# A change to a kernel

A Trainium2 kernel in raw Bass. Each change is traced through the code before it is run; then its result is given, and at the end why.

## The inputs

From the reference program:

~~~python
D_MODEL = 1024
BATCH = 1
SEQ = 128
DEPTH = 2
DEC_BATCH = 1
DEC_SEQ = 512
PAST_LEN = 128
GRID_W = 64
HEAD_DIM = 64
GQA_HEADS = 8
GQA_KV_HEADS = 2
GQA_GROUP = GQA_HEADS // GQA_KV_HEADS
GLA_HEADS = 4
GLA_DK = 64
GLA_DV = 128
GLA_RANK = 16
GLA_TAU = 16.0
GLA_CHUNK = 64
DIFF_HEADS = 4
DIFF_DV = 2 * HEAD_DIM
N_BRANCH = 3
BRANCH_W = 512
FFN_HIDDEN = ((8 * D_MODEL + 3 * 256 - 1) // (3 * 256)) * 256
ROPE_THETA = 10000.0
Q_BLOCK = 128
EPS = 1e-6
SPLIT_SIZES = (
    GQA_HEADS * HEAD_DIM, GQA_KV_HEADS * HEAD_DIM, GQA_KV_HEADS * HEAD_DIM,
    GLA_HEADS * GLA_DK, GLA_HEADS * GLA_DK, GLA_HEADS * GLA_DV, 2 * GLA_RANK, GLA_HEADS * GLA_DV,
    DIFF_HEADS * 2 * HEAD_DIM, DIFF_HEADS * 2 * HEAD_DIM, DIFF_HEADS * DIFF_DV,
    N_BRANCH * D_MODEL,
)
N_IN = sum(SPLIT_SIZES)
kernel_name = 'hybrid_diffusion_gqa_gla_diffattn_step'
~~~

The reference program's inputs, by name, type and shape:

~~~text
x_prompt: float32 [1, 128, 1024]
x_sample: float32 [1, 512, 1024]
c: float32 [1, 1024]
cache_gqa_k: float32 [1, 2, 128, 2, 64]
cache_gqa_v: float32 [1, 2, 128, 2, 64]
state_gla: float32 [1, 2, 2, 4, 64, 128]
cache_diff_k: float32 [1, 2, 128, 4, 2, 64]
cache_diff_v: float32 [1, 2, 128, 4, 128]
c_ctx: float32 [1024]
w_mod: float32 [2, 1024, 6144]
b_mod: float32 [2, 6144]
norm1: float32 [2, 1024]
norm2: float32 [2, 1024]
w_in: float32 [2, 1024, 6944]
gqa_q_norm: float32 [2, 64]
gqa_k_norm: float32 [2, 64]
gla_alpha_up: float32 [2, 2, 16, 256]
gla_alpha_bias: float32 [2, 2, 256]
gla_out_norm: float32 [2, 128]
diff_q_norm: float32 [2, 64]
diff_k_norm: float32 [2, 64]
diff_lambda: float32 [2, 4, 64]
diff_sub_norm: float32 [2, 128]
w_branch: float32 [2, 3, 512, 1024]
w_out: float32 [2, 1024, 1024]
w_ffn_in: float32 [2, 1024, 5632]
w_ffn_out: float32 [2, 2816, 1024]
~~~

## The kernel

This version passes the check below. Parts that the changes do not touch are left out, as marked.

~~~python
import math
from contextlib import ExitStack, contextmanager
import numpy as np
import concourse.bass as bass
from concourse import mybir
F32 = mybir.dt.float32
F32R = mybir.dt.float32r
I32 = mybir.dt.int32
ACT = mybir.ActivationFunctionType
ALU = mybir.AluOpType
AX = mybir.AxisListType
ds = bass.ds
P = 128
D = 1024
KT = D // P
DEPTH = 2
SEQ, DEC, PAST = 128, 512, 128
TT = (SEQ + DEC) // P
# ... lines 19 to 24 stand in the diff
RANK = 16
TAU = 16.0
CH = 64
NCH = T // CH
# ... lines 29 to 32 left out
W256 = 256
# ... lines 34 to 36 left out
K_ID, K_ONE, K_LAM = 0, 128, 258
# ... lines 38 to 44 left out
        self.sem, self.base, self.local = sem, 0, 0
    def step(self, ins, by=1):
        ins.then_inc(self.sem, by)
        self.local += by
        return self.sem, self.base + self.local
# ... lines 50 to 65 left out
    step = buf.ap[-1][0]
# ... lines 67 to 73 left out
class Stages:
    def __init__(self, nc, ctx):
        self.nc, self.ctx, self.sems = nc, ctx, {}
        at = self.at
# ... lines 78 to 85 left out
        def place(name, shape):
            t = at(name, shape, small[0])
            small[0] += -(-4 * int(np.prod(shape[1:])) // 32) * 32
            return t
        self.cst = place("cst", [P, K_COLS])
# ... lines 91 to 93 left out
        self.mod = place("mod", [P, 48, 2])
        self.aff = place("aff", [P, 2, KT, 2])
        self.nw = place("nw", [P, DEPTH, 2, KT])
        self.nlam = place("nlam", [P, DEPTH, 4])
# ... lines 98 to 100 left out
        self.sml = place("sml", [P, 160])
# ... lines 102 to 106 left out
        self.mrow = at("mrow", [P, 4, 512], 77824 + 8192)
# ... lines 108 to 138 left out
        self.g_sq = place("g_sq", [P, 2, P])
        self.rq = at("rq", [P, 8, TT, P], x1)
        self.glr = at("glr", [P, TT, BW], x1 + 20480)
        self.kv = at("kv", [P, 11, TT + 1, P], x0)
        a = x0 + 33792
        self.r_sq = at("r_sq", [P, 2 * T], a)
        self.r_t = at("r_t", [P, 2 * T], a + 5120)
        self.r_c = at("r_c", [P, 4, TT, HD], a + 10240)
# ... lines 147 to 157 stand in the diff
        self.gate = at("gate", [P, 2, T], x1 + 20480)
        self.gy = at("gy", [P, 2, T], x1 + 25600)
        n = x1 + 10240
        self.n_x = at("n_x", [P, 4, T], n)
        self.n_sq = at("n_sq", [P, 3, T], n + 10240)
        self.n_st = place("n_st", [P, 16])
        self.gH = at("gH", [P, 12, T], x0, F32R)
        self.gL = at("gL", [P, 12, T], x0 + 30720, F32R)
# ... lines 166 to 168 left out
        self.ps = ctx.enter_context(nc.psum_tensor("ps", [P, 8, 512], F32))
    def at(self, name, shape, offset, dt=F32):
        return self.nc.alloc_sbuf_tensor_at(name, shape, dt, offset=16512 + offset)
    def sem(self, name):
        if name not in self.sems:
            self.sems[name] = self.ctx.enter_context(self.nc.semaphore(name))
        return self.sems[name]
# ... lines 176 to 184 left out
def halves(ap):
    return ap.rearrange("p (h c) -> p h c", h=2)
def high_part(nc, m, act, slot, loaded, used=None):
# ... lines 188 to 207 left out
def next_low(engine, m, eng, nxt, to=None):
# ... lines 209 to 211 left out
def took_loads(sp, m, by=16):
    for slot in range(2):
# ... lines 214 to 216 left out
def load_out(sp, m, w, L, s, k0, nk, cols, slot, sem):
    src = w[ds(L, 1), k0 * P:(k0 + nk) * P, ds(s * cols, cols)].rearrange("a (k p) c -> p (a k) c", p=P)
# ... lines 219 to 231 left out
def transposed_tile(nc, m, slot, col, cols, nk, aH, aL, k0, pair, ks=None):
# ... lines 233 to 253 left out
def mod_slab(nc, pe, m, s, loaded, bank, at=None):
    pe.wait_ge(m.sem(f"mod_loaded{s % 4}"), 16 * loaded)
    return mod_groups(nc, m, m.modw[s % 4], bank, (s % 2) * W256 if at is None else at)
# ... lines 257 to 264 left out
def turn_mod(nc, m, n, bank, at=0):
    for t in range(n):
        last = nc.tensor.matmul(m.ps[:, bank, at + 2 * t:at + 2 * t + 2], m.mrow[:, t // 4, (t % 4) * P:(t % 4 + 1) * P],
                                m.sel[:, :], start=True, stop=True)
    return last
def add_mod_bias(nc, m, L, bank, t, n, at=0):
# ... lines 271 to 273 left out
def affine(nc, m, dve, order, L, n):
    first = (8, 32)[n]
    done = order.step(nc.vector.tensor_scalar(m.aff[:, n, :, :], m.mod[:, first:first + KT, :], 1.0, None, ALU.add))
# ... lines 277 to 281 left out
        last = nc.tensor.matmul(m.ps[:, bank + col // 512, col % 512:col % 512 + P],
                                m.n_st[:, 5 + n:6 + n].broadcast_to([P, P]), m.cst[:, K_ID:K_ID + P],
                                start=True, stop=True)
# ... lines 285 to 287 left out
        ins = engine.tensor_scalar(seg, seg, m.aff[:, which, k, c:c + 1], m.mod[:, (0, 24)[which] + k, c:c + 1],
                                   ALU.mult, ALU.add)
    return ins
def gla(nc, m, d, L, nxt):
    units = [(hp, dr) for hp in range(2) for dr in range(2)]
    def ds_at(idx, rows=slice(0, P)):
        tt, half = idx // 2, idx % 2
# ... lines 295 to 301 left out
                        sp.wait_ge(m.sem("slab_used"), 4 * u - 3 + j)
                    load_mod(sp, m, d, L, 8 + 4 * u + j)
                if u:
                    sp.wait_ge(m.sem("o_done"), 5 * u)
# ... lines 306 to 348 left out
                act.wait_ge(m.sem("slab_used"), 4 * u + 4)
# ... lines 350 to 379 left out
                    mod_slab(nc, pe, m, j, u + 1, 4 + j // 2).then_inc(m.sem("slab_used"), 1)
# ... lines 381 to 385 left out
                def scores(tt):
                    a = 5 * u + tt
                    if a >= 1:
                        pe.wait_ge(m.sem("a_masked"), a)
                    for hh in range(2):
                        h = slice(64 * hh, 64 * hh + 64)
                        last = nc.tensor.matmul(m.ps[:, 6 + hh, 0:P], tok(m.g_ki[h, :], tt),
                                                tok(m.g_qd[h, :], tt), start=True, stop=True)
                    last.then_inc(m.sem("a_done"), 1)
# ... lines 395 to 398 left out
                    pe.wait_ge(m.sem("mod_copied"), u)
# ... lines 400 to 422 left out
                    last.then_inc(m.sem("o_done"), 1)
                mod_slab(nc, pe, m, 3, u + 1, 5).then_inc(m.sem("slab_used"), 1)
# ... lines 425 to 436 left out
            def inverse(hp):
                return order.step(nc.vector.reciprocal(m.g_st[:, 40 + 10 * hp:50 + 10 * hp],
                                                       m.g_st[:, 20 + 10 * hp:30 + 10 * hp]))
# ... lines 440 to 477 left out
                    dve.wait_ge(m.sem("o_done"), 5 * u)
# ... lines 479 to 508 left out
                        dve.wait_ge(m.sem("o_done"), a - 1)
# ... lines 510 to 515 left out
                add_mod_bias(nc, m, L, 2, 16 + 8 * u, 8).then_inc(m.sem("mod_copied"), 1)
# ... lines 517 to 530 left out
                    dve.wait_ge(m.sem("o_done"), a + 1)
# ... lines 532 to 538 left out
            dve.wait_ge(m.sem("mod_copied"), 4)
# ... lines 540 to 546 left out
def project_attention(nc, m, d, L):
# ... lines 548 to 550 left out
    def place(s):
        if s < 4:
            return m.rq[:, 2 * s:2 * s + 2, :, :]
        b = {4: 8, 5: 0, 6: 2, 7: 4, 8: 6}[s]
        return m.kv[:, b:b + 2, 0:TT, :]
# ... lines 556 to 564 left out
    with m.block() as block:
# ... lines 566 to 595 left out
        def _(act):
# ... lines 597 to 608 left out
            def high(s):
# ... lines 610 to 612 left out
            for s in range(n):
# ... lines 614 to 622 left out
                            act.wait_ge(m.sem("turned"), turn + 1)
# ... lines 624 to 630 left out
                if s in normed:
# ... lines 632 to 637 left out
                                         ).then_inc(m.sem("squares"), 1)
# ... lines 639 to 641 left out
                    nc.scalar.activation(m.r_st[:, 1, 0:10 * nb], m.r_st[:, 0, 0:10 * nb], ACT.Sqrt, scale=1.0 / HD,
                                         bias=m.cst[:, K_LAM + 4:K_LAM + 5]).then_inc(m.sem("head_std"), 1)
                    q += 1
        @block.vector
        def _(dve):
# ... lines 647 to 649 left out
            for s, (_, kind) in enumerate(slabs):
# ... lines 651 to 656 left out
                dve.wait_ge(m.sem("squares"), q + 1)
# ... lines 658 to 664 left out
                marks = []
# ... lines 666 to 682 left out
                for b in range(nb):
                    xb = x[:, b, :, :].rearrange("p t (g u f) -> p (t g) u f", u=2, f=16)
                    tb = m.r_t[:, b * T:(b + 1) * T].rearrange("p (g u f) -> p g u f", u=2, f=16)[:, :, ::-1, :]
                    ins = nc.vector.tensor_tensor(xb, xb, tb, ALU.add)
                    if s == 4 or b == 0:
                        done = order.step(ins)
                if s == 4:
                    dve.wait_ge(*done)
                    for h in range(2):
                        ins = nc.vector.tensor_copy(m.kv[:, 10, 0:TT, (1 - h) * HD:(2 - h) * HD],
# ... lines 693 to 697 left out
        def _(pe):
            turn = 0
            for s in range(n):
                pe.wait_ge(m.sem("low_ready"), s + 1)
                for tt in range(TT):
# ... lines 703 to 706 left out
                    for after, buf, b, tiles, _ in turns[s]:
                        if after == tt:
                            pe.wait_ge(m.sem("normed"), s - 1)
                            if tiles > TT:
                                pe.wait_ge(m.sem("caches"), 6 * 16)
# ... lines 712 to 745 stand in the diff
            if more:
                for j in range(8):
                    if j >= 4:
                        sp.wait_ge(m.sem("slab_used"), j - 3)
                    load_mod(sp, m, d, L + 1, j)
            for j in range(2):
                next_load(sp, m, nxt, j, *(("slab_used", 8) if more else ()))
# ... lines 753 to 970 stand in the diff
                dve.wait_ge(*done)
                order.step(affine(nc, m, dve, order, L + 1, 0))
def merge(nc, m, d, L, nxt):
    rows = [m.rq[:, b, :, :] for b in range(4)] + \
           [m.glr[:, :, b * P:(b + 1) * P] for b in range(4)] + [m.rq[:, 4 + b, :, :] for b in range(4)]
    pairs = KT // 2
    with m.block() as block:
        @block.sync
        def _(sp):
            took_loads(sp, m)
            def loads(dp, first=0):
                for i in range(first, 3):
                    for kind in range(2):
                        sp.wait_ge(m.sem("low_ready"), dp * 6 + 2 * i + kind + 1)
                        load_merge(sp, m, d, L, dp, i, kind, m.sem(f"slab_loaded{kind}"))
# ... lines 986 to 992 left out
        def _(act):
            act.sem_inc(m.sem("gates_ready"), 2)
            act.sem_inc(m.sem("high_ready"), 1)
            nc.scalar.activation(m.sml[:, 20:40], m.sml[:, 0:20], ACT.Sqrt, scale=1.0 / P,
                                 bias=m.cst[:, K_LAM + 4:K_LAM + 5]).then_inc(m.sem("o_std"), 1)
            def high(dp, s):
                slot = s % 2
                act.wait_ge(m.sem(f"slab_loaded{slot}"), dp * 48 + 16 * (s // 2 + 1))
                act.wait_ge(m.sem("tile_done"), dp * 12 + 2 * s + 2)
# ... lines 1002 to 1008 stand in the diff
                if t == 8:
                    high(0, 1)
            def split(ks):
                for k in ks:
                    act.wait_ge(m.sem("mixed"), 4 * (k // 2 + 1))
                    nc.scalar.activation(m.hH[:, k, :], m.mix[:, k, :], ACT.Copy).then_inc(m.sem("mix_high"), 1)
            def round_(dp, first, last):
# ... lines 1016 to 1034 left out
        def _(dve):
            order = Signal(m.sem("dve_order"))
            dve.sem_inc(m.sem("low_ready"), 3)
            dve.sem_inc(m.sem("gated"), 2)
# ... lines 1039 to 1041 left out
            def low(dp, s):
                slot = s % 2
                n = SLAB if slot == 0 else 1024
                dve.wait_ge(m.sem("high_ready"), dp * 6 + s + 1)
                nc.vector.tensor_tensor(m.wL[:, slot, 0:n], m.raw[:, slot, 0:n], m.wH[:, slot, 0:n].bitcast(F32),
                                        ALU.subtract).then_inc(m.sem("low_ready"), 1)
# ... lines 1048 to 1055 stand in the diff
                    nc.vector.tensor_tensor(o, o, inv, ALU.mult).then_inc(m.sem("o_normed"), 1)
                if t == 8:
                    low(0, 1)
            def split(ks):
# ... lines 1060 to 1063 left out
            def round_(dp, first, last):
                for i in range(3):
# ... lines 1066 to 1072 left out
                    for c in range(2):
# ... lines 1074 to 1077 left out
                        nc.vector.tensor_tensor(halves(y), halves(m.gate[:, c, :]), m.ps[:, 4 + 2 * c:6 + 2 * c, 0:HALF],
                                                ALU.mult).then_inc(m.sem("gated"), 1)
                        dve.wait_ge(m.sem("gated"), dp * 6 + 2 * i + c + 1 + 2)
                        if i:
                            nc.vector.tensor_tensor(mix, mix, y, ALU.add).then_inc(m.sem("mixed"), 1)
                            dve.wait_ge(m.sem("mixed"), dp * 4 + 2 * i + c - 1)
            round_(0, True, False)
            for dp in range(1, pairs - 1):
                round_(dp, False, False)
            round_(pairs - 1, False, True)
            split((6, 7))
        @block.tensor
# ... lines 1090 to 1097 stand in the diff
                b = 2 * (2 + t % 2)
                for tt in range(CTX):
                    c = (tt % 2) * P + CH * (tt // 2)
                    nc.tensor.transpose(m.ps[:, b + tt // 2, c:c + P], rows[t][:, tt, :], m.cst[:, K_ID:K_ID + P])
                for h in range(2):
                    r = slice(CH * h, CH * h + CH)
                    c = 256 * (1 - h)
# ... lines 1105 to 1111 stand in the diff
            pe.wait_ge(m.sem("turned_low"), 12)
            def round_(dp, first):
                for i in range(3):
                    if not (first and i == 0):
                        pe.wait_ge(m.sem("low_ready"), dp * 6 + 2 * i + 3)
                        for c in range(2):
                            pe.wait_ge(m.sem("gates_ready"), dp * 6 + 2 * i + c + 1)
                            transposed_tile(nc, m, 0, c * P, W256, KT, m.hH, m.hL, 0, c).then_inc(m.sem("tile_done"), 1)
                    pe.wait_ge(m.sem("low_ready"), dp * 6 + 2 * i + 4)
                    for c in range(2):
                        pe.wait_ge(m.sem("gated"), dp * 6 + 2 * i + c + 1)
                        transposed_tile(nc, m, 1, c * P, W256, 4, m.oH, m.oL, 4 * i, 2 + c).then_inc(m.sem("tile_done"), 1)
# ... lines 1124 to 1126 left out
def add_gated(nc, m, k, gate_col, pair, signal):
    x = m.xT[:, ds(k, 1), :].rearrange("p a t -> p (a t)")
    src = psum_segments(m.ps, pair)
    for c, seg in enumerate(segments(x)):
        g = m.mod[:, ds(k + gate_col, 1), c:c + 1].rearrange("p a b -> p (a b)")
        ins = nc.vector.scalar_tensor_tensor(out=seg, in0=src[c], scalar=g, in1=seg, op0=ALU.mult, op1=ALU.add)
# ... lines 1133 to 1153 left out
def tile_count(slab):
    kind, _, _, s = slab
    return {OUT: 2, IN: 2, BACK: 1, COLS: 1 if s == 4 else 2, ROWS: TT}[kind]
def slab_size(slab):
    kind, _, nk, _ = slab
    return nk * (P if kind == BACK else W256)
def load_slab(sp, m, d, L, n, slab, sem):
    kind, f0, nk, s = slab
    to = m.slot_raw[n % 3][:, 0:slab_size(slab)].rearrange("p (k c) -> p k c", k=nk)
# ... lines 1163 to 1213 left out
def copy_gla_tile(nc, m, act, slab, c, t, done):
    kind, _, _, s = slab
    act.wait_ge(m.sem("tile_done"), done)
    if kind == ROWS:
        dst = m.lv if s < 2 else m.lg
# ... lines 1219 to 1223 left out
def head(nc, m, d):
    slabs = gla_slabs()
    N = len(slabs)
    at_load = loads_of(slabs)
    order8 = [0, 4, 1, 5, 2, 6, 3, 7]
    first = [sum(tile_count(x) for x in slabs[:n]) for n in range(N)]
# ... lines 1230 to 1238 left out
                    sp.wait_ge(m.sem("slab_used"), q - 4)
# ... lines 1240 to 1298 left out
                act.wait_ge(m.sem("slab_used"), 2 * p + 2)
# ... lines 1300 to 1394 left out
                    mod_groups(nc, m, m.head_w[q % 5], 6, part * W256).then_inc(m.sem("slab_used"), 1)
# ... lines 1396 to 1420 left out
def tail(nc, m, d, L):
    more = L + 1 < DEPTH
    slabs = tail_slabs(more)
    N = len(slabs)
# ... lines 1425 to 1650 left out
                last.then_inc(m.sem("turned"), 1)
# ... lines 1652 to 1654 left out
                dve.wait_ge(m.sem("turned"), tt + 1)
# ... lines 1656 to 1672 left out
        for L in range(DEPTH):
# ... lines 1674 to 1701 left out
    for half, pos in enumerate((t // 64, t % 64)):
# ... lines 1703 to 1725 left out
~~~

## The check

Each version is built for the chip and then run in the instruction-level simulator with its race detector on. The run must end, and the outputs must be finite and agree with the reference within bounds. A version can fail by a data race, a semaphore race, a deadlock, NaN or inf, wrong values, a read of memory that it has not written, or a refusal by the build. The simulator fills memory that was never written with NaN and refuses most reads of bytes that still belong to an earlier tile.

## Change 1, to the kernel above

~~~diff
--- before.py
+++ after.py
@@ -19,6 +19,7 @@
 CTX = TT - 1
 HALF = 320
 TILE_AT = [0, 128, 384, 512, 256]
+POS = [0, 1, 3, 4, 2]
 T = 2 * HALF
 HD = 64
 BW = 512
@@ -147,11 +148,11 @@
         self.r_s = at("r_s", [P, 4, TT, HD], a + 15360)
         self.r_tab = at("r_tab", [P, 2, TT, HD], a + 20480)
         self.r_st = at("r_st", [P, 4, 20], a + 23040)
-        self.e = at("e", [P, 4, T], a)
-        self.eT = at("eT", [P, 2, TT, P], a + 10240)
-        self.a_st = at("a_st", [P, 32, 8], a + 15360)
-        self.o_sq = at("o_sq", [P, 2, 2, P], a + 16384)
-        self.a_q = at("a_q", [P, 4, 16], a + 18432)
+        self.e = at("e", [P, 3, 2 * T], a)
+        self.eT = at("eT", [P, 2, 10, P], a + 15360)
+        self.a_st = at("a_st", [P, 36, 7], a + 25600)
+        self.o_sq = at("o_sq", [P, 2, P], a + 26624)
+        self.a_q = place("a_q", [P, 4, 16])
         self.oH = at("oH", [P, 12, T], x0, F32R)
         self.oL = at("oL", [P, 12, T], x0 + 30720, F32R)
         self.mix = at("mix", [P, KT, T], x1)
@@ -712,34 +713,64 @@
                             if turn:
                                 pe.wait_ge(m.sem("turned_copied"), turn)
                             for t in range(tiles):
-                                last = nc.tensor.transpose(m.ps[:, 6 + t // 4, (t % 4) * P:(t % 4 + 1) * P],
+                                to = POS[t] if turn < 4 else t
+                                last = nc.tensor.transpose(m.ps[:, 6 + to // 4, (to % 4) * P:(to % 4 + 1) * P],
                                                            buf[:, b, t, :], m.cst[:, K_ID:K_ID + P])
                             last.then_inc(m.sem("turned"), 1)
                             turn += 1
+KEYS = [[0, 1, 2, 3, TT], [TT, 0, 1, 2, 3]]
 def attention(nc, m, d, L, nxt):
-    def gqa(qt, h):
-        return (qt, h // 2, h % 2, 8 if h // 4 == h % 2 else 10, 9, h // 4 * HD, (h % 2) * HD, None)
-    def quad(j):
-        return (CTX, 2 * j, None, None, None, None, None, "gqa" if j < 2 else "diff")
-    items = []
+    more = L + 1 < DEPTH
+    steps = []
     for qt in range(CTX):
-        items += [(qt, 4 + h, mp, h, 4 + h, 0, 0, mp) for h in range(4) for mp in range(2)]
-        items += [quad(qt)] + [gqa(qt, h) for h in range(8)]
-    units = [i for i, it in enumerate(items) if it[7] != 0]
-    unit_of = {i: u for u, i in enumerate(units)}
-    def blocks(i):
-        return {"gqa": 4, "diff": 2}.get(items[i][7], TT)
-    def mixes(upto):
-        return sum(items[j][7] in (1, "diff") for j in units[:upto + 1])
-    keys = [0, 1, 2, 3, TT]
-    def pair(i, n):
-        return m.ps[:, 2 * (i % 3):2 * (i % 3) + 2, :].rearrange("p b c -> p (b c)")[:, 0:n * P]
-    def quad_scores(i):
-        return m.ps[:, 2 * (i % 3):2 * (i % 3) + 2, 0:2 * P].rearrange("p b (j c) -> p b j c", c=P)
-    def quad_st(i):
-        return m.a_q[:, items[i][1] // 2, :]
-    more = L + 1 < DEPTH
-    mod_at = {2 + 5 * j: j for j in range(8)} if more else {}
+        for j in range(4):
+            steps += [("gqa", qt, j), ("diff", qt, j)]
+        steps.append(("ctx gqa" if qt < 2 else "ctx diff", CTX, 2 * (qt % 2)))
+    S = len(steps)
+    kind_of = [kind for kind, _, _ in steps]
+    e_blocks = {"gqa": 10, "diff": 5, "ctx gqa": 4, "ctx diff": 2}
+    o_blocks = {"gqa": 1, "diff": 1, "ctx gqa": 2, "ctx diff": 2}
+    parts_of = {"gqa": 2, "diff": 1, "ctx gqa": 1, "ctx diff": 1}
+    mod_at = {2 + 3 * j: j for j in range(8)} if more else {}
+    chunks, of_step = [], []
+    def add_chunk(first, n, o, mod, by):
+        c = len(chunks)
+        chunks.append((first, n, o, mod, by, sum(x[4] == by for x in chunks) + 1))
+        of_step[-1].append(c)
+    for s, kind in enumerate(kind_of):
+        of_step.append([])
+        n, o = e_blocks[kind], s - 1 if s else None
+        first = 0
+        while n - first > 4 or (n - first == 4 and o is not None):
+            add_chunk(first, 4, None, None, "act")
+            first += 4
+        add_chunk(first, n - first, o, None, "act" if kind == "diff" and s and kind_of[s - 1] == "gqa" else "dve")
+        if s in mod_at:
+            add_chunk(0, 0, None, mod_at[s], "act")
+    of_step.append([])
+    add_chunk(0, 0, S - 1, None, "dve")
+    e_count = [sum(parts_of[k] for k in kind_of[:s]) for s in range(S)]
+    o_chunk = {o: c for c, (_, _, o, _, _, _) in enumerate(chunks) if o is not None}
+    squares = [sum({"diff": 1, "ctx diff": 2}.get(k, 0) for k in kind_of[:s]) for s in range(S)]
+    def freed(c):
+        return m.sem({"act": "chunk_copied_act", "dve": "chunk_copied_dve"}[chunks[c][4]]), chunks[c][5]
+    def done_of(c):
+        return sum(x[3] is None for x in chunks[:c + 1])
+    def turned(s):
+        return done_of(max(c for c in of_step[s] if chunks[c][1]))
+    def bank(c):
+        return m.ps[:, 6 + c % 2, :]
+    def score_set(s):
+        return m.ps[:, 3 * (s % 2):3 * (s % 2) + 3, :].rearrange("p b c -> p (b c)")
+    def both(s):
+        flat_set = score_set(s)
+        return bass.AP(flat_set.tensor, flat_set.offset, [list(flat_set.ap[0]), [896, 2], [1, T]])
+    def quad(s):
+        flat_set = score_set(s)
+        return bass.AP(flat_set.tensor, flat_set.offset, [list(flat_set.ap[0]), [1024, 2], [P, 2], [1, P]])
+    def quad_st(s):
+        kind, _, j = steps[s]
+        return m.a_q[:, (0 if kind == "ctx gqa" else 2) + j // 2, :]
     with m.block() as block:
         @block.sync
         def _(sp):
@@ -753,218 +784,230 @@
             next_loaded(sp, m, nxt)
         @block.tensor
         def _(pe):
-            def scores(i):
-                qt, qb, half, kb, *_ = items[i]
-                j = i - 3
-                if j in unit_of:
-                    pe.wait_ge(m.sem("p_copied"), unit_of[j] + 1)
-                elif j >= 0:
-                    pe.wait_ge(m.sem("exp_done"), j + 1)
-                b = 2 * (i % 3)
+            def scores(s):
+                kind, qt, j = steps[s]
+                b = 3 * (s % 2)
+                if s >= 2:
+                    pe.wait_ge(m.sem("exp_done"), 2 * (s - 2) + 2)
+                low, high = slice(0, 64), slice(64, 128)
                 if qt < CTX:
-                    h = slice(64 * half, 64 * half + 64)
-                    q = m.rq[h, qb, qt, :]
-                    nc.tensor.matmul(m.ps[:, b, :], q, m.kv[h, kb, 0:4, :].rearrange("p t c -> p (t c)"),
-                                     start=True, stop=True)
-                    last = nc.tensor.matmul(m.ps[:, b + 1, 0:P], q, m.kv[h, kb, TT, :], start=True, stop=True)
+                    if kind == "gqa":
+                        qb, pos, kb = j, POS[qt], ((8, 10), (10, 8))[j // 2]
+                    else:
+                        qb, pos, kb = 4 + j, qt, (j, j)
+                    nc.tensor.matmul(m.ps[:, b + 1, 0:P], m.rq[low, qb, pos, :], m.kv[low, kb[0], TT, :],
+                                     start=True, stop=True).then_inc(m.sem("tail_scored"), 1)
+                    nc.tensor.matmul(m.ps[:, b + 2, :], m.rq[high, qb, pos, :],
+                                     m.kv[high, kb[1], 0:4, :].rearrange("p t c -> p (t c)"), start=True, stop=True)
+                    nc.tensor.matmul(m.ps[:, b, :], m.rq[low, qb, pos, :],
+                                     m.kv[low, kb[0], 0:4, :].rearrange("p t c -> p (t c)"), start=True, stop=True)
+                    pe.wait_ge(m.sem("tail_scored"), sum(x[1] < CTX for x in steps[:s + 1]))
+                    last = nc.tensor.matmul(m.ps[:, b + 1, 384:512], m.rq[high, qb, pos, :], m.kv[high, kb[1], TT, :],
+                                            start=True, stop=True)
                 else:
-                    for half in range(2):
-                        for j in range(2):
-                            h = slice(64 * half, 64 * half + 64)
-                            kb = gqa(qt, 2 * (qb + j) + half)[3] if qb < 4 else qb - 4 + j
-                            last = nc.tensor.matmul(m.ps[:, b + half, j * P:(j + 1) * P], m.rq[h, qb + j, qt, :],
+                    for i in range(2):
+                        for half, h in enumerate((low, high)):
+                            if kind == "ctx gqa":
+                                qb, pos, kb = j + i, POS[CTX], ((8, 10), (10, 8))[j // 2][half]
+                            else:
+                                qb, pos, kb = 4 + j + i, CTX, j + i
+                            last = nc.tensor.matmul(m.ps[:, b + 2 * half, i * P:(i + 1) * P], m.rq[h, qb, pos, :],
                                                     m.kv[h, kb, CTX, :], start=True, stop=True)
                 last.then_inc(m.sem("scores"), 1)
-            def weigh(u):
-                i = units[u]
-                mp = items[i][7]
-                slot = (i - 1) % 4 if mp == 1 else i % 4
-                pe.wait_ge(m.sem("exp_done"), i + 1)
-                if mp in (1, "diff"):
-                    pe.wait_ge(m.sem("mixed"), mixes(u))
-                for n in range(blocks(i)):
-                    last = nc.tensor.transpose(m.ps[:, 2 * (i % 3) + n // 4, (n % 4) * P:(n % 4 + 1) * P],
-                                               m.e[:, slot, n * P:(n + 1) * P], m.cst[:, K_ID:K_ID + P])
-                last.then_inc(m.sem("p_turned"), 1)
-            def values(u):
-                qt, qb, _, _, vb, vc, _, mp = items[units[u]]
-                pe.wait_ge(m.sem("p_copied"), u + 1)
-                if u >= 2:
-                    pe.wait_ge(m.sem("o_copied"), u - 1)
-                if u in mod_at:
-                    pe.wait_ge(m.sem("mod_copied"), mod_at[u] + 1)
-                if qt < CTX:
-                    w = HD if mp is None else P
-                    for n, kt in enumerate(keys):
-                        last = nc.tensor.matmul(m.ps[:, 6 + u % 2, 0:w], m.eT[:, u % 2, n, :], m.kv[:, vb, kt, vc:vc + w],
-                                                start=(n == 0), stop=(n == len(keys) - 1))
+            def values(s, out):
+                kind, qt, j = steps[s]
+                for c in of_step[s]:
+                    if chunks[c][1]:
+                        pe.wait_ge(*freed(c))
+                eT = m.eT[:, s % 2, :, :]
+                if kind == "gqa":
+                    v = slice(j // 2 * HD, (j // 2 + 1) * HD)
+                    for n in range(5):
+                        for half in range(2):
+                            last = nc.tensor.matmul(out[half * HD:(half + 1) * HD, 0:P], m.kv[:, 9, KEYS[half][n], v],
+                                                    eT[:, 5 * half + n, :], start=(n == 0), stop=(n == 4))
+                elif kind == "diff":
+                    for n in range(5):
+                        last = nc.tensor.matmul(out[:, 0:P], eT[:, n, :], m.kv[:, 4 + j, KEYS[0][n], :],
+                                                start=(n == 0), stop=(n == 4))
+                elif kind == "ctx gqa":
+                    v = slice(j // 2 * HD, (j // 2 + 1) * HD)
+                    for i in range(2):
+                        for half in range(2):
+                            last = nc.tensor.matmul(out[half * HD:(half + 1) * HD, i * P:(i + 1) * P], m.kv[:, 9, CTX, v],
+                                                    eT[:, 2 * half + i, :], start=True, stop=True)
                 else:
-                    for n in range(blocks(units[u])):
-                        v = m.kv[:, 9, CTX, qb // 2 * HD:(qb // 2 + 1) * HD] if mp == "gqa" else m.kv[:, qb + n, CTX, :]
-                        w = HD if mp == "gqa" else P
-                        last = nc.tensor.matmul(m.ps[:, 6 + u % 2, n * w:(n + 1) * w], m.eT[:, u % 2, n, :], v,
+                    for i in range(2):
+                        last = nc.tensor.matmul(out[:, i * P:(i + 1) * P], eT[:, i, :], m.kv[:, 4 + j + i, CTX, :],
                                                 start=True, stop=True)
-                last.then_inc(m.sem("o_done"), 1)
+                return last
             scores(0)
             scores(1)
-            for i in range(len(items)):
-                if i + 2 < len(items):
-                    scores(i + 2)
-                if i in unit_of:
-                    weigh(unit_of[i])
-                    if unit_of[i] >= 1:
-                        values(unit_of[i] - 1)
-                    u = unit_of[i]
-                    if u in mod_at:
-                        j = mod_at[u]
-                        pe.wait_ge(m.sem("o_copied"), u - 1)
-                        mod_slab(nc, pe, m, j, j // 4 + 1, 6 + u % 2, 0).then_inc(m.sem("slab_used"), 1)
-            values(len(units) - 1)
+            for s in range(S + 1):
+                if s + 2 < S:
+                    scores(s + 2)
+                for c in of_step[s]:
+                    first, n, o, mod, _, _ = chunks[c]
+                    if c >= 2:
+                        pe.wait_ge(*freed(c - 2))
+                    if n:
+                        parts = parts_of[kind_of[s]]
+                        pe.wait_ge(m.sem("e_ready"), e_count[s] + min(parts, (first + n + 4) // 5))
+                        for i in range(n):
+                            b = first + i
+                            last = nc.tensor.transpose(bank(c)[:, i * P:(i + 1) * P], m.e[:, s % 3, b * P:(b + 1) * P],
+                                                       m.cst[:, K_ID:K_ID + P])
+                    if o is not None:
+                        last = values(o, bank(c)[:, n * P:])
+                    if mod is not None:
+                        last = mod_slab(nc, pe, m, mod, mod // 4 + 1, 6 + c % 2, 0)
+                        last.then_inc(m.sem("slab_used"), 1)
+                    else:
+                        last.then_inc(m.sem("chunk_done"), 1)
             if more:
-                pe.wait_ge(m.sem("p_copied"), len(units))
+                pe.wait_ge(*freed(max(c for c, x in enumerate(chunks) if x[3] is not None)))
                 turn_mod(nc, m, 16, 0).then_inc(m.sem("mod_turned"), 1)
         @block.gpsimd
         def _(pool):
-            done = 0
-            for u, i in enumerate(units):
-                qt, qb, *_, mp = items[i]
-                if mp in (1, "diff"):
-                    done += 1
-                    pool.wait_ge(m.sem("o_squared"), done)
-                    for j in range(1 if mp == 1 else 2):
-                        o = m.rq[:, qb + j, qt, :]
+            for s, (kind, qt, j) in enumerate(steps):
+                if kind in ("diff", "ctx diff"):
+                    for i in range(1 if kind == "diff" else 2):
+                        pool.wait_ge(m.sem("o_squared"), squares[s] + i + 1)
+                        o = m.rq[:, 4 + j + i, qt, :]
                         nc.gpsimd.tensor_tensor(o, o, m.subn[:, L, :], ALU.mult).then_inc(m.sem("pool_order"), 1)
         @block.scalar
         def _(act):
-            def exp(i):
-                act.wait_ge(m.sem("maximum"), i + 1)
-                old = [u for u, j in enumerate(units) if j <= i - 4 or (items[j][7] == 1 and j - 1 <= i - 4)]
-                if old:
-                    act.wait_ge(m.sem("p_turned"), old[-1] + 1)
-                if items[i][0] < CTX:
-                    ins = nc.scalar.activation(m.e[:, i % 4, :], pair(i, TT), ACT.Exp, bias=m.a_st[:, i % 32, 0:1],
-                                               accum_out=m.a_st[:, i % 32, 1:2])
+            def exp(s):
+                act.wait_ge(m.sem("maximum"), s + 1)
+                if s >= 3:
+                    act.wait_ge(m.sem("chunk_done"), turned(s - 3))
+                if steps[s][1] < CTX:
+                    for half in range(2):
+                        nc.scalar.activation(m.e[:, s % 3, half * T:(half + 1) * T], both(s)[:, half, :], ACT.Exp,
+                                             bias=m.a_st[:, s, half:half + 1], accum_out=m.a_st[:, s, 2 + half:3 + half]
+                                             ).then_inc(m.sem("exp_done"), 1)
                 else:
                     for n in range(4):
-                        ins = nc.scalar.activation(m.e[:, i % 4, n * P:(n + 1) * P], quad_scores(i)[:, n // 2, n % 2, :],
-                                                   ACT.Exp, bias=quad_st(i)[:, n:n + 1], accum_out=quad_st(i)[:, 4 + n:5 + n])
-                ins.then_inc(m.sem("exp_done"), 1)
-            def copy(u):
-                i = units[u]
-                n = blocks(i)
-                act.wait_ge(m.sem("p_turned"), u + 1)
-                if u >= 2:
-                    act.wait_ge(m.sem("o_done"), u - 1)
-                nc.scalar.activation(m.eT[:, u % 2, 0:n, :].rearrange("p t c -> p (t c)"), pair(i, n), ACT.Copy
-                                     ).then_inc(m.sem("p_copied"), 1)
-            def square(u):
-                qt, qb, *_, mp = items[units[u]]
-                if mp in (1, "diff"):
-                    act.wait_ge(m.sem("o_copied"), u + 1)
-                    if mixes(u) > 2:
-                        act.wait_ge(m.sem("o_squared"), mixes(u) - 2)
-                    for j in range(1 if mp == 1 else 2):
-                        g = (qb + j - 4) * TT + qt
-                        ins = nc.scalar.activation(m.o_sq[:, mixes(u) % 2, j, :], m.rq[:, qb + j, qt, :], ACT.Square,
-                                                   accum_out=m.sml[:, g:g + 1])
-                    ins.then_inc(m.sem("o_squared"), 1)
+                        ins = nc.scalar.activation(m.e[:, s % 3, n * P:(n + 1) * P], quad(s)[:, n // 2, n % 2, :], ACT.Exp,
+                                                   bias=quad_st(s)[:, n:n + 1], accum_out=quad_st(s)[:, 4 + n:5 + n])
+                    ins.then_inc(m.sem("exp_done"), 2)
+            def square(s):
+                kind, qt, j = steps[s]
+                act.wait_ge(*freed(o_chunk[s]))
+                for i in range(1 if kind == "diff" else 2):
+                    g, n = (j + i) * TT + qt, squares[s] + i
+                    if n >= 2:
+                        act.wait_ge(m.sem("o_squared"), n - 1)
+                    nc.scalar.activation(m.o_sq[:, n % 2, :], m.rq[:, 4 + j + i, qt, :], ACT.Square,
+                                         accum_out=m.sml[:, g:g + 1]).then_inc(m.sem("o_squared"), 1)
             exp(0)
-            for i in range(len(items)):
-                if i + 1 < len(items):
-                    exp(i + 1)
-                if i in unit_of:
-                    copy(unit_of[i])
-                    if unit_of[i] >= 2:
-                        square(unit_of[i] - 2)
-                    if unit_of[i] in mod_at:
-                        u, j = unit_of[i], mod_at[unit_of[i]]
-                        act.wait_ge(m.sem("slab_used"), j + 1)
-                        nc.scalar.activation(m.mrow[:, j // 2, (j % 2) * W256:(j % 2 + 1) * W256],
-                                             m.ps[:, 6 + u % 2, 0:W256], ACT.Copy).then_inc(m.sem("mod_copied"), 1)
-                if i == (60 if more else 4):
+            for s in range(S + 1):
+                if s + 1 < S:
+                    exp(s + 1)
+                for c in of_step[s]:
+                    first, n, o, mod, by, _ = chunks[c]
+                    if mod is not None:
+                        act.wait_ge(m.sem("slab_used"), mod + 1)
+                        nc.scalar.activation(m.mrow[:, mod // 2, (mod % 2) * W256:(mod % 2 + 1) * W256],
+                                             bank(c)[:, 0:W256], ACT.Copy).then_inc(m.sem("chunk_copied_act"), 1)
+                    elif by == "act":
+                        act.wait_ge(m.sem("chunk_done"), done_of(c))
+                        ins = nc.scalar.activation(m.eT[:, s % 2, first:first + n, :].rearrange("p t c -> p (t c)"),
+                                                   bank(c)[:, 0:n * P], ACT.Copy)
+                        if o is not None:
+                            _, qt, j = steps[o]
+                            ins = nc.scalar.activation(m.rq[:, j, POS[qt], :], bank(c)[:, n * P:(n + 1) * P], ACT.Copy)
+                        ins.then_inc(m.sem("chunk_copied_act"), 1)
+                if s >= 2 and kind_of[s - 2] in ("diff", "ctx diff"):
+                    square(s - 2)
+                if s == (28 if more else 3):
                     next_high(nc, m, act, nxt)
-            square(len(units) - 2)
-            square(len(units) - 1)
+            if kind_of[S - 1] in ("diff", "ctx diff"):
+                square(S - 1)
         @block.vector
         def _(dve):
             order = Signal(m.sem("dve_order"))
-            def maximum(i):
-                dve.wait_ge(m.sem("scores"), i + 1)
-                if items[i][0] < CTX:
-                    ins = nc.vector.tensor_reduce(m.a_st[:, i % 32, 0:1], pair(i, TT), AX.X, ALU.max, negate=True)
+            def maximum(s):
+                dve.wait_ge(m.sem("scores"), s + 1)
+                if steps[s][1] < CTX:
+                    ins = nc.vector.tensor_reduce(m.a_st[:, s, 0:2], both(s), AX.X, ALU.max, negate=True)
                 else:
-                    ins = nc.vector.tensor_reduce(quad_st(i)[:, 0:4].rearrange("p (b j) -> p b j", b=2), quad_scores(i),
+                    ins = nc.vector.tensor_reduce(quad_st(s)[:, 0:4].rearrange("p (b j) -> p b j", b=2), quad(s),
                                                   AX.X, ALU.max, negate=True)
                 ins.then_inc(m.sem("maximum"), 1)
-            def inverse(u):
-                i = units[u]
-                dve.wait_ge(m.sem("exp_done"), i + 1)
-                if items[i][0] == CTX:
-                    a = quad_st(i)
-                    done = order.step(nc.vector.reciprocal(a[:, 8:12], a[:, 4:8]))
-                    if items[i][7] == "diff":
+            def weigh(s):
+                kind = kind_of[s]
+                a = m.a_st[:, s, :]
+                e = m.e[:, s % 3, :]
+                if kind == "gqa":
+                    for half in range(2):
+                        dve.wait_ge(m.sem("exp_done"), 2 * s + half + 1)
+                        done = order.step(nc.vector.reciprocal(a[:, 4 + half:5 + half], a[:, 2 + half:3 + half]))
                         dve.wait_ge(*done)
-                        done = order.step(nc.vector.scalar_tensor_tensor(out=a[:, 12:14], in0=a[:, 4:6],
-                                                                         scalar=m.nlam[:, L, 0:1], in1=a[:, 10:12],
-                                                                         op0=ALU.mult, op1=ALU.mult))
-                        dve.wait_ge(*done)
-                        for j in range(2):
-                            first, second = [m.e[:, i % 4, n * P:(n + 1) * P] for n in (j, 2 + j)]
-                            ins = nc.vector.scalar_tensor_tensor(out=first, in0=second, scalar=a[:, 12 + j:13 + j],
-                                                                 in1=first, op0=ALU.mult, op1=ALU.add)
-                        ins.then_inc(m.sem("mixed"), 1)
+                        eh = e[:, half * T:(half + 1) * T]
+                        nc.vector.tensor_scalar(eh, eh, a[:, 4 + half:5 + half], None, ALU.mult
+                                                ).then_inc(m.sem("e_ready"), 1)
                     return done
-                n = TT * P
-                a = m.a_st[:, i % 32, :]
-                done = order.step(nc.vector.reciprocal(a[:, 2:3], a[:, 1:2]))
-                if items[i][7] == 1:
-                    b = m.a_st[:, (i - 1) % 32, :]
+                dve.wait_ge(m.sem("exp_done"), 2 * s + 2)
+                if kind == "diff":
+                    done = order.step(nc.vector.reciprocal(a[:, 4:6], a[:, 2:4]))
                     dve.wait_ge(*done)
-                    done = order.step(nc.vector.scalar_tensor_tensor(out=a[:, 3:4], in0=b[:, 1:2], scalar=m.nlam[:, L, 0:1],
-                                                                     in1=a[:, 2:3], op0=ALU.mult, op1=ALU.mult))
+                    done = order.step(nc.vector.scalar_tensor_tensor(out=a[:, 6:7], in0=a[:, 2:3], scalar=m.nlam[:, L, 0:1],
+                                                                     in1=a[:, 5:6], op0=ALU.mult, op1=ALU.mult))
                     dve.wait_ge(*done)
-                    nc.vector.scalar_tensor_tensor(out=m.e[:, (i - 1) % 4, 0:n], in0=m.e[:, i % 4, 0:n],
-                                                   scalar=a[:, 3:4], in1=m.e[:, (i - 1) % 4, 0:n],
-                                                   op0=ALU.mult, op1=ALU.add).then_inc(m.sem("mixed"), 1)
-                    done = order.step(nc.vector.reciprocal(a[:, 2:3], b[:, 1:2]))
+                    tail_, main = slice(T, T + P), slice(T + P, 2 * T)
+                    nc.vector.scalar_tensor_tensor(out=e[:, 0:512], in0=e[:, main], scalar=a[:, 6:7], in1=e[:, 0:512],
+                                                   op0=ALU.mult, op1=ALU.add)
+                    nc.vector.scalar_tensor_tensor(out=e[:, 512:T], in0=e[:, tail_], scalar=a[:, 6:7], in1=e[:, 512:T],
+                                                   op0=ALU.mult, op1=ALU.add).then_inc(m.sem("e_ready"), 1)
+                    return done
+                a = quad_st(s)
+                done = order.step(nc.vector.reciprocal(a[:, 8:12], a[:, 4:8]))
+                dve.wait_ge(*done)
+                if kind == "ctx gqa":
+                    eq = e[:, 0:512].rearrange("p (n c) -> p n c", n=4)
+                    nc.vector.tensor_tensor(eq, eq, a[:, 8:12].unsqueeze(2).broadcast_to([P, 4, P]), ALU.mult
+                                            ).then_inc(m.sem("e_ready"), 1)
+                    return done
+                done = order.step(nc.vector.scalar_tensor_tensor(out=a[:, 12:14], in0=a[:, 4:6], scalar=m.nlam[:, L, 0:1],
+                                                                 in1=a[:, 10:12], op0=ALU.mult, op1=ALU.mult))
+                dve.wait_ge(*done)
+                for j in range(2):
+                    first, second = e[:, j * P:(j + 1) * P], e[:, (2 + j) * P:(3 + j) * P]
+                    ins = nc.vector.scalar_tensor_tensor(out=first, in0=second, scalar=a[:, 12 + j:13 + j], in1=first,
+                                                         op0=ALU.mult, op1=ALU.add)
+                ins.then_inc(m.sem("e_ready"), 1)
                 return done
-            def out(u, done):
-                i = units[u]
-                qt, qb, half, _, _, _, oc, mp = items[i]
-                dve.wait_ge(*done)
-                dve.wait_ge(m.sem("o_done"), u + 1)
-                if qt == CTX:
-                    a = quad_st(i)
-                    if mp == "gqa":
-                        dst = m.rq[:, qb:qb + 2, qt, :].rearrange("p j (h c) -> p h j c", h=2)
-                        src = m.ps[:, 6 + u % 2, 0:4 * HD].rearrange("p (h j c) -> p h j c", h=2, j=2)
-                        inv = a[:, 8:12].rearrange("p (h j) -> p h j", h=2).unsqueeze(3).broadcast_to([P, 2, 2, HD])
-                    else:
-                        dst = m.rq[:, qb:qb + 2, qt, :]
-                        src = m.ps[:, 6 + u % 2, 0:2 * P].rearrange("p (j c) -> p j c", j=2)
-                        inv = a[:, 8:10].unsqueeze(2).broadcast_to([P, 2, P])
-                    nc.vector.tensor_tensor(dst, src, inv, ALU.mult).then_inc(m.sem("o_copied"), 1)
-                    return
-                if mp is None and half == 0:
-                    dve.wait_ge(m.sem("scores"), i + 2)
-                w = HD if mp is None else P
-                nc.vector.tensor_scalar(m.rq[:, qb, qt, oc:oc + w], m.ps[:, 6 + u % 2, 0:w], m.a_st[:, i % 32, 2:3],
-                                        None, ALU.mult).then_inc(m.sem("o_copied"), 1)
+            def out(s, src):
+                kind, qt, j = steps[s]
+                if kind == "gqa":
+                    return nc.vector.tensor_copy(m.rq[:, j, POS[qt], :], src[:, 0:P])
+                if kind == "diff":
+                    return nc.vector.tensor_scalar(m.rq[:, 4 + j, qt, :], src[:, 0:P], m.a_st[:, s, 4:5], None, ALU.mult)
+                src = src[:, 0:2 * P].rearrange("p (j c) -> p j c", j=2)
+                if kind == "ctx gqa":
+                    return nc.vector.tensor_copy(m.rq[:, j:j + 2, POS[CTX], :], src)
+                inv = quad_st(s)[:, 8:10].unsqueeze(2).broadcast_to([P, 2, P])
+                return nc.vector.tensor_tensor(m.rq[:, 4 + j:6 + j, CTX, :], src, inv, ALU.mult)
             maximum(0)
             maximum(1)
-            marks = []
-            for i in range(len(items)):
-                if i in unit_of and items[i][7] != 1:
-                    marks.append(inverse(unit_of[i]))
-                elif items[i][7] == 0:
-                    marks.append(inverse(unit_of[i + 1]))
-                if i + 2 < len(items):
-                    maximum(i + 2)
-                if i in unit_of and unit_of[i] >= 1:
-                    out(unit_of[i] - 1, marks[unit_of[i] - 1])
-                if i == (62 if more else 6):
+            for s in range(S + 1):
+                if s < S:
+                    weigh(s)
+                if s + 2 < S:
+                    maximum(s + 2)
+                for c in of_step[s]:
+                    first, n, o, mod, by, _ = chunks[c]
+                    if by == "dve":
+                        dve.wait_ge(m.sem("chunk_done"), done_of(c))
+                        if n:
+                            ins = nc.vector.tensor_copy(m.eT[:, s % 2, first:first + n, :].rearrange("p t c -> p (t c)"),
+                                                        bank(c)[:, 0:n * P])
+                        if o is not None:
+                            ins = out(o, bank(c)[:, n * P:])
+                        ins.then_inc(m.sem("chunk_copied_dve"), 1)
+                if s == (30 if more else 5):
                     next_low(nc.vector, m, dve, nxt)
-            out(len(units) - 1, marks[-1])
             if more:
                 dve.wait_ge(m.sem("mod_turned"), 1)
                 done = order.step(add_mod_bias(nc, m, L + 1, 0, 0, 16))
@@ -1002,7 +1045,11 @@
                 n = SLAB if slot == 0 else 1024
                 nc.scalar.activation(m.wH[:, slot, 0:n], m.raw[:, slot, 0:n], ACT.Copy).then_inc(m.sem("high_ready"), 1)
             for t in range(12):
-                act.wait_ge(m.sem("turned"), t + 1)
+                if t < 4:
+                    nc.scalar.activation(m.oH[:, t, :], m.rq[:, t, :, :].rearrange("p t c -> p (t c)"), ACT.Copy
+                                         ).then_inc(m.sem("turned_high"), 1)
+                    continue
+                act.wait_ge(m.sem("turned"), t - 3)
                 pair = 2 + t % 2
                 nc.scalar.activation(halves(m.oH[:, t, :]), m.ps[:, 2 * pair:2 * pair + 2, 0:HALF], ACT.Copy
                                      ).then_inc(m.sem("turned_high"), 1)
@@ -1048,8 +1095,14 @@
             for t in range(12):
                 dve.wait_ge(m.sem("turned_high"), t + 1)
                 pair = 2 + t % 2
-                nc.vector.tensor_tensor(halves(m.oL[:, t, :]), m.ps[:, 2 * pair:2 * pair + 2, 0:HALF],
-                                        halves(m.oH[:, t, :]).bitcast(F32), ALU.subtract).then_inc(m.sem("turned_low"), 1)
+                high = m.oH[:, t, :].bitcast(F32)
+                if t < 4:
+                    ins = nc.vector.tensor_tensor(m.oL[:, t, :], m.rq[:, t, :, :].rearrange("p t c -> p (t c)"), high,
+                                                  ALU.subtract)
+                else:
+                    ins = nc.vector.tensor_tensor(halves(m.oL[:, t, :]), m.ps[:, 2 * pair:2 * pair + 2, 0:HALF],
+                                                  halves(high), ALU.subtract)
+                ins.then_inc(m.sem("turned_low"), 1)
                 if 1 <= t < 5:
                     o = m.rq[:, 3 + t, :, :]
                     inv = m.sml[:, 40 + TT * (t - 1):40 + TT * t].unsqueeze(2).broadcast_to([P, TT, P])
@@ -1090,8 +1143,8 @@
         def _(pe):
             pe.sem_inc(m.sem("tile_done"), 4)
             steps = [(c, k) for c in range(2) for k in range(KT)]
-            for t in range(12):
-                if t >= 2:
+            for t in range(4, 12):
+                if t >= 6:
                     pe.wait_ge(m.sem("turned_low"), t - 1)
                 if t >= 8:
                     pe.wait_ge(m.sem("o_normed"), t - 7)
@@ -1105,7 +1158,7 @@
                     last = nc.tensor.transpose(m.ps[:, b + h, c:c + CH], rows[t][r, CTX, :],
                                                m.cst[r, K_ID + CH * h:K_ID + CH * h + CH])
                 last.then_inc(m.sem("turned"), 1)
-                for c, k in steps[4 * t // 3:4 * (t + 1) // 3]:
+                for c, k in steps[2 * t - 8:2 * t - 6]:
                     last = transposed_tile(nc, m, 0, c * P, W256, KT, m.hH, m.hL, 0, c, [k])
                     if k == KT - 1:
                         last.then_inc(m.sem("tile_done"), 1)
~~~

### Trace

1. The hunks in order.
   - `POS = [0, 1, 3, 4, 2]` is added.
   - The SBUF layout of `e`, `eT`, `a_st`, `o_sq` changes, and `a_q` moves to the `place` area.
   - `project_attention` transposes tile `t` to position `POS[t]` for `turn < 4`.
   - `attention` is rewritten around `steps` and `chunks`: score sets in banks 0-2 and 3-5, chunks in banks 6 and 7, semaphores `tail_scored`, `chunk_done`, `chunk_copied_act`, `chunk_copied_dve`, `e_ready`.
   - `merge` reads `rq` directly for `t < 4`, and PE transposes only `t` 4 to 11.

2. Layout. Relative to `a`, `e` takes 3·1280·4 = 15360 bytes. `eT` takes 2·10·128·4 = 10240 and ends at 25600. `a_st` takes 36·7·4 = 1008, under the 1024 left before `o_sq` at 26624. `o_sq` takes 1024 and ends at 27648. `kv` takes 11·6·128·4 = 33792, exactly where `a` starts, so the end is x0+61440, the extent `oL` already has. The address of `modw` and the limit of the small area are left out. `a_q` adds 256 bytes there. Nothing printed conflicts.

3. Schedule. `CTX` is 4, so there are 4·9 = 36 steps, matching `a_st`. Chunks by hand: step 0 (gqa, 10 blocks) gives 4, 4, 2. Step 1 (diff, 5 blocks) gives 4 and 1+o, both by act. Step 8 (ctx gqa after diff) gives 4, then 0+o. Step 9 (gqa after ctx) gives 4, 4, 2+o where o has two blocks: 4·128 = 512 columns, one bank. Step 35 (ctx diff) gives 2+o. No chunk exceeds a bank.

4. Do row tiles collide in bank b+1? The low tail goes to columns 0:128 and the high tail to 384:512. The Trainium skill's PSUM page says different row tiles must not write one bank at once. The line `pe.wait_ge(m.sem("tail_scored"), sum(...))` makes the second wait for the first's completion: 1 at step 0, 8 at step 7, 32 at step 34. Between them, high writes b+2 and low writes b. Context steps keep low in b and high in b+2. Closed.

5. Does `both(s)` cover what was written? Half 0 reads 0..639, which is bank b plus 128 columns. Half 1 starts at 896 = 512+384 and runs to 1535, so it is tail first, then four tiles. `KEYS[1] = [TT, 0, 1, 2, 3]` matches. For diff, `main` = T+P..2T adds to 0:512 and `tail_` to 512:T, which pairs the same keys. `quad` uses stride 1024, bank b+2.

6. Score reuse: `scores(s)` waits `exp_done` ≥ 2(s-2)+2. Exp adds 1+1 or, for context, 2, so totals stay 2 per step. `exp` itself follows `maximum`, so both readers have left the bank. The Trainium skill's overview gives compute semaphores an increment of 1, which leaves some doubt about `then_inc(m.sem("exp_done"), 2)`. The helper `Signal.step(self, ins, by=1)` passes a variable amount to the same call, so the printed interface takes an amount.

7. Slots. `exp(3)` writes e slot 0 and waits `chunk_done` ≥ `turned(0)` = 3, the last transposes of step 0. `eT[s % 2]` is rewritten after `chunk_done` of a chunk in step s, while `values(s-2)` sat in step s-1's chunk, earlier on PE, where matmuls complete in order. `chunk_done` skips mod chunks, and `done_of` counts exactly the non-mod ones.

8. Banks 6 and 7: `pe.wait_ge(*freed(c - 2))` picks the semaphore of the engine that reads chunk c-2 and its own count. Each chunk is read by one engine. Mod chunks are counted under act, and act increments once for them. Neighbouring chunks lie in different banks, so ACT and DVE do not meet.

9. `e_ready` for gqa: first 0, n 4 needs 1 (blocks 0-3 are half 0); first 4 needs (4+4+4)//5 = 2; last needs 2. Each half adds one. Diff and context add one each, as `parts_of` says.

10. Can the queues stall? At iteration s DVE does `weigh(s)` (needs `exp(s)`, issued by ACT at s-1), then `maximum(s+2)` (needs `scores(s+2)`, first on PE at s, needing `exp(s)`), then chunks. ACT does `exp(s+1)` with maximum(s+1) from DVE's s-1. PE's frees come from chunks at or before s. At s = 36 only `values(35)` remains, `square(34)` runs in the loop, and `square(35)` follows. No cycle.

11. gqa values: output [64 features, 128 queries] at partitions 0 and 64, two groups open in one bank. Does one start clear the other? The Trainium skill's PSUM page makes the zero region the written quadrants, here 0-1 and 2-3, so they are independent. Transposes in lower columns need no later accumulation. Dividing `e` before the transpose is right because queries are then on partitions. The `kb` pairs (8,10) and (10,8) equal the removed `8 if h // 4 == h % 2 else 10`.

12. DVE scalars: every reciprocal is followed by `dve.wait_ge(*done)`, so `out` reading `a_st[:, s, 4:5]` or `quad_st` columns 8:10 has its order. Squares wait for `freed(o_chunk[s])`, and `o_sq[n % 2]` waits n-1. Pool waits `squares[s] + i + 1`.

13. Mod tail: mods sit at steps 2, 5, ..., 23; `turn_mod` waits the last mod copy. It writes bank 0, last used by step 34, whose exp is behind the `e_ready` wait PE already passed. `next_high` at 28 comes after step 23, so `slab_used` 8 is reachable.

14. `POS`: writes of queries at `POS[t]` agree with reads at `POS[qt]`, and outputs land in place. Whether the first four turns are `rq` blocks 0-3 rests on `turns`, left out; `place(s)` puts slabs 0 and 1 there. The old merge put ctx at 256..383 and tiles 2 and 3 at 384 and 512, exactly 128·POS.

15. Merge counts: `turned` for t=4 is 1 = t-3. PE at t=6 waits `turned_low` 5, covering t=4, the same bank pair. `steps[2 * t - 8:2 * t - 6]` spans 0..16. `o_normed` for t=8 comes from DVE's t=1, which no longer needs PE. `mix` overlaps `rq`, but DVE reaches it after its own reads and `turned_high` 12.

16. No printed fault stands. The riskiest new access is the pair of row-tiled matmuls sharing bank b+1, closed by `tail_scored`. Residual doubt: the increment of 2, unseen addresses, and the order of `turns`. The forecast is a pass.

Verdict before the run: it passes the check (chance of passing: 80 in 100).

### Result

The version passed the check. It also gave the right result on a Trainium2 chip.

## Why change 1 passed

A near version failed with a data race:

~~~text
PsumBankConflict: PSUM bank conflict (core 0): PE WRITE(ps) and the earlier Activation READ(ps) both use PSUM bank 6, partitions 0-31, and nothing orders them: the earlier instruction is Activation instruction #241 and engine PE is only synchronized with Activation instructions through #240.
Prior Instruction I-5235 : ACT Activation wait:S[slab_used]>=1 out=[dt.float32@mrow_75_set:[[2048, 128], [1, 256]]] in=[dt.float32@ps_set+3072:[[4096, 128], [1, 256]], 0, 1, 0] func=ActivationFunctionType.Copy  update:S[mod_copied]++1
[cut]
~~~

From that version to this one (the hunks that bear on the fault; 4 others are left out):

~~~diff
--- before.py
+++ after.py
@@ -911,6 +910,5 @@
                         act.wait_ge(m.sem("slab_used"), mod + 1)
                         nc.scalar.activation(m.mrow[:, mod // 2, (mod % 2) * W256:(mod % 2 + 1) * W256],
-                                             bank(c)[:, 0:W256], ACT.Copy).then_inc(m.sem("mod_copied"), 1)
-                        act.sem_inc(m.sem("chunk_copied_act"), 1)
+                                             bank(c)[:, 0:W256], ACT.Copy).then_inc(m.sem("chunk_copied_act"), 1)
                     elif by == "act":
                         act.wait_ge(m.sem("chunk_done"), done_of(c))
~~~

The easiest place to break is the handover of banks 6 and 7. Before chunk c, PE runs `pe.wait_ge(*freed(c - 2))`, so the increment must mean that the earlier reader has finished.

In the near version the mod copy carried only `.then_inc(m.sem("mod_copied"), 1)`. `chunk_copied_act` was raised by a separate `act.sem_inc(m.sem("chunk_copied_act"), 1)`. The message names that copy: it waits `S[slab_used]>=1`, reads `ps_set+3072` (bank 6), and updates only `S[mod_copied]++1`. By the code this is chunk 8, at the end of step 2. The next use of bank 6 is chunk 10, whose wait is `chunk_copied_act` ≥ 7. The separate increment supplied the 7, so PE was synchronized only through #240, not #241. The PE instruction itself is cut; chunk 10's first transpose is likely.

Now `.then_inc(m.sem("chunk_copied_act"), 1)` sits on the copy itself. The rule comes from the Trainium skill's PSUM page: an engine-attached update fires on completion, while a sequencer increment waits only for dispatch. The message agrees. The same page lists an overlap in one bank and quadrant as a hardware error. The near version on a chip: not run.

The trace in hindsight. The forecast was right. Step 8 decided it: each bank is freed by its reader's own count, and "act increments once for them". That closes the count, but it never says that the increment is attached to the copy, which is what separates the two versions at the reported fault.



Step 6's doubt over `then_inc(m.sem("exp_done"), 2)` is settled by the simulator and by the right result on the chip. Steps 2 and 14 rested on left-out lines: the addresses of the small area and `modw`, and the order of `turns`; the result shows no fault from them. Step 16 ranked the two row tiles in bank b+1 as riskiest; `tail_scored` does order them, but the near version failed elsewhere.

To carry over. When a change hands PSUM banks between engines by semaphore, check for each reader that the increment the next writer waits on is attached to the reading instruction itself or to a later compute instruction of that engine, or comes behind a wait for such an increment or an explicit drain; a separate `sem_inc` right after it, with neither, has the right count without signalling completion.
